# A change to a kernel

A Trainium2 kernel in raw Bass. Each change is traced through the code before it is run; then its result is given, and at the end why.

## The inputs

From the reference program:

~~~python
D_MODEL = 1024
BATCH = 1
SEQ = 512
DEPTH = 1
DEC_BATCH = 8
DEC_SEQ = 8
PAST_LEN = 4096
PAGE_SIZE = 128
RET_HEADS = 4
RET_DK = 128
RET_DV = 128
GLA_HEADS = 4
GLA_DK = 64
GLA_DV = 128
GLA_GATE_RANK = 16
GLA_GATE_NORM = 16.0
CHUNK = 64
ROPE_BASE = 10000.0
N_EXPERTS = 64
TOP_K = 8
N_GROUPS = 8
TOPK_GROUPS = 4
EXPERT_FF = 256
SHARED_FF = 256
ROUTED_SCALE = 2.5
MOE_BLOCK = 128
EPS = 1e-6
RET_QK_W = RET_HEADS * RET_DK
RET_V_W = RET_HEADS * RET_DV
GLA_QK_W = GLA_HEADS * GLA_DK
GLA_V_W = GLA_HEADS * GLA_DV
MIX_W = RET_V_W + GLA_V_W
IN_WIDTHS = (RET_QK_W, RET_QK_W, RET_V_W, RET_V_W,
             GLA_QK_W, GLA_QK_W, GLA_V_W, GLA_V_W, GLA_GATE_RANK)
IN_W = sum(IN_WIDTHS)
IN_SPLITS = tuple(int(s) for s in np.cumsum(IN_WIDTHS)[:-1])
kernel_name = "hybrid_retention_gla_moe_step"
_drawn_inputs = setup_inputs
def setup_inputs(seed: int = 0) -> dict:
    key = jax.random.key(seed)
    ks = jax.random.split(key, 32)
    f32 = jnp.float32
    def nrm(k, shape, scale):
        return jax.random.normal(k, shape, f32) * scale
    L = DEPTH
    D = D_MODEL
    return {
        "x_prompt": nrm(ks[0], (BATCH, SEQ, D), 1.0),
        "x_sample": nrm(ks[1], (DEC_BATCH, DEC_SEQ, D), 1.0),
        "state_ret": nrm(ks[2], (L, DEC_BATCH, RET_HEADS, RET_DK, RET_DV), 0.5),
        "state_gla": nrm(ks[3], (L, DEC_BATCH, GLA_HEADS, GLA_DK, GLA_DV), 1.0),
        "c_prompt": nrm(ks[4], (BATCH, D), 1.0),
        "c_sample": nrm(ks[5], (DEC_BATCH, D), 1.0),
        "w_ada": nrm(ks[6], (L, D, 6 * D), 0.2 * D ** -0.5),
        "b_ada": nrm(ks[7], (L, 6 * D), 0.02),
        "norm_pre_mix": 1.0 + nrm(ks[8], (L, D), 0.05),
        "norm_post_mix": 1.0 + nrm(ks[9], (L, D), 0.05),
        "norm_pre_ffn": 1.0 + nrm(ks[10], (L, D), 0.05),
        "norm_post_ffn": 1.0 + nrm(ks[11], (L, D), 0.05),
        "w_in": nrm(ks[12], (L, D, IN_W), D ** -0.5),
        "gla_gate_up": nrm(ks[13], (L, GLA_GATE_RANK, GLA_QK_W), GLA_GATE_RANK ** -0.5),
        "gla_gate_bias": nrm(ks[14], (L, GLA_QK_W), 0.1),
        "ret_norm_w": 1.0 + nrm(ks[15], (L, RET_HEADS, RET_DV), 0.05),
        "ret_norm_b": nrm(ks[16], (L, RET_HEADS, RET_DV), 0.02),
        "gla_norm_w": 1.0 + nrm(ks[17], (L, GLA_HEADS, GLA_DV), 0.05),
        "w_out": nrm(ks[18], (L, MIX_W, D), MIX_W ** -0.5),
        "w_router": nrm(ks[19], (L, D, N_EXPERTS), D ** -0.5),
        "router_bias": nrm(ks[20], (L, N_EXPERTS), 0.01),
        "w_exp_gate": nrm(ks[21], (L, N_EXPERTS, D, EXPERT_FF), D ** -0.5),
        "w_exp_up": nrm(ks[22], (L, N_EXPERTS, D, EXPERT_FF), D ** -0.5),
        "w_exp_down": nrm(ks[23], (L, N_EXPERTS, EXPERT_FF, D), EXPERT_FF ** -0.5),
        "w_sh_gate": nrm(ks[24], (L, D, SHARED_FF), D ** -0.5),
        "w_sh_up": nrm(ks[25], (L, D, SHARED_FF), D ** -0.5),
        "w_sh_down": nrm(ks[26], (L, SHARED_FF, D), SHARED_FF ** -0.5),
    }
def setup_inputs(seed=0):
    import zlib
    import numpy as np
    out = dict(_drawn_inputs(seed))
    spreads = {}
    factors = {'norm_post_mix': 6.328,
     'norm_pre_ffn': 2.808,
     'norm_post_ffn': 8.0,
     'ret_norm_w': 6.888,
     'ret_norm_b': 8.0,
     'gla_norm_w': 5.802}
    for name, (base, spread) in spreads.items():
        noise = np.random.default_rng([zlib.crc32(name.encode()), seed]).standard_normal(out[name].shape)
        drawn = base * np.exp(spread * noise) if base else spread * noise
        out[name] = jnp.asarray(drawn.astype(out[name].dtype))
    for name, factor in factors.items():
        out[name] = (out[name] * factor).astype(out[name].dtype)
    return out
~~~

## The kernel

This version passes the check below. Parts that the changes do not touch are left out, as marked.

~~~python
import concourse.bass as bass
from concourse import mybir
from concourse.alu_op_type import AluOpType as ALU
from contextlib import ExitStack
import numpy as np
F32 = mybir.dt.float32
F32R = mybir.dt.float32r
BF16 = mybir.dt.bfloat16
I32 = mybir.dt.int32
U32 = mybir.dt.uint32
ACT = mybir.ActivationFunctionType
AX = mybir.AxisListType
P = 128
D = 1024
KT = D // P
SEQ, SB, SS = 512, 8, 8
NS = SB * SS
N = SEQ + NS
PT = SEQ // P
NT = PT + 1
ROWS = [P] * PT + [NS]
H, DK, GK, DV, RANK = 4, 128, 64, 128, 16
# ... lines 23 to 39 left out
NCOND = 1 + SB
# ... lines 41 to 64 left out
for _n, _w in [("ident", P), ("selp", P), ("sels", NS), ("ones", P), ("before", P), ("maskg", P), ("gmid", P), ("gcum", P), ("gend", P),
               ("gmid_s", NS), ("gcum_s", NS), ("gend_s", NS), ("maskg_s", NS), ("chunk", 2), ("chunk_s", SB),
               ("dret", H * SEQ), ("dret_s", H * NS), ("cos", NT * 64), ("sin", NT * 64), ("kpow", NT * H),
               ("qpow_s", H * NS), ("seq_cols", SB * NS), ("seq_rows", SB),
# ... lines 69 to 73 left out
PROJ0 = MOD0 + 6 * D
WORK0 = PROJ0 + NT * IN_W
HT0 = WORK0 + 10752
ST0 = HT0 + KT * N
ARENA_W = ST0 + 6 * D
RING_AT = [WORK0, ST0]
GU_AT = [WORK0, ST0, PROJ0, PROJ0 + NT * D]
W_COLS = (2 * KT * FF, FK * D)
def _constants():
# ... lines 83 to 104 left out
    gates(NS, SS, "_s")
# ... lines 106 to 109 left out
    put("dret_s", np.stack([np.where((t >= j) & (t // SS == j // SS), np.float64(g) ** np.maximum(t - j, 0), 0) * scale
# ... lines 111 to 113 left out
    pos = np.concatenate([np.arange(SEQ), np.tile(PAST + np.arange(SS), SB), np.zeros(P - NS)]).astype(np.float32)
# ... lines 115 to 119 left out
    for h, g in enumerate(GAMMA):
        for n in range(PT):
            kp[:, n, h] = np.float64(g) ** (SEQ - 1 - (n * P + i)) * scale
        kp[:NS, PT, h] = np.float64(g) ** (SS - 1 - np.arange(NS) % SS) * scale
        qp[:, h, :] = np.float64(g) ** (np.arange(NS) % SS + 1)
    put("kpow", kp)
    put("qpow_s", qp)
    put("seq_cols", np.broadcast_to(np.arange(NS)[None, None, :] // SS == np.arange(SB)[None, :, None], (P, SB, NS)))
    put("seq_rows", np.arange(NS)[:, None] // SS == np.arange(SB)[None, :])
    put("selp", np.tile(np.eye(CG)[:, [0] * P], (4, 1)))
    put("sels", np.tile(np.arange(CG)[:, None] == 1 + np.arange(NS)[None, :] // SS, (4, 1)))
    put("upto", np.arange(E)[:, None] <= np.arange(E)[None, :])
    put("count", np.broadcast_to(i[None, :], (P, P)))
    put("slot_of", np.broadcast_to(np.arange(T)[None, :] * SPREAD % T, (P, T)))
# ... lines 134 to 137 left out
def hybrid_step(nc, x_prompt, x_sample, state_ret, state_gla, c_prompt, c_sample, w_ada, b_ada, norm_pre_mix,
                norm_post_mix, norm_pre_ffn, norm_post_ffn, w_in, gla_gate_up, gla_gate_bias, ret_norm_w,
                ret_norm_b, gla_norm_w, w_out, w_router, router_bias, w_exp_gate, w_exp_up, w_exp_down, w_sh_gate,
                w_sh_up, w_sh_down, consts, y_prompt, y_sample, ret_p, gla_p, ret_s, gla_s, mod_rows, h2_rows, expert_rows, kept_rows):
    ctx = ExitStack()
    with ctx:
        def sb(name, shape, dt=F32):
            return ctx.enter_context(nc.sbuf_tensor(name, shape, dt))
        def sem(name):
            return ctx.enter_context(nc.semaphore(name))
# ... lines 148 to 154 left out
        w_hi = [over_arena("w_hi0", WORK0 + KT * GW, [P, KT, GW]), over_arena("w_hi1", ST0, [P, KT, GW])]
        w_lo = [over_arena("w_lo0", WORK0 + 2 * KT * GW, [P, KT, GW]), over_arena("w_lo1", ST0 + KT * GW, [P, KT, GW])]
# ... lines 157 to 163 left out
        POS0 = PROJ0 + 10 * D
# ... lines 165 to 172 left out
        def region(at, *dims, rows=P, start=0):
            n = int(np.prod(dims))
            v = arena[start:start + rows, at:at + n]
            if len(dims) == 2:
                return v.rearrange("p (a b) -> p a b", a=dims[0])
            if len(dims) == 3:
                return v.rearrange("p (a b c) -> p a b c", a=dims[0], b=dims[1])
            if len(dims) == 4:
                return v.rearrange("p (a b c d) -> p a b c d", a=dims[0], b=dims[1], c=dims[2])
            return v
        def K(name, rows=P):
# ... lines 184 to 186 left out
        proj = region(PROJ0, NT, IN_W)
        hT = region(HT0, KT, N)
        cond = region(_consts["dret"][0] + D, D, rows=NCOND)
        w_mod1 = [region(PROJ0 + 2 * D * k, 4, 512) for k in range(KT)]
        norm_mix = region(PROJ0 + 2 * D * KT, D)
        mod1 = region(ST0, 512)
        mod1_bias = region(ST0 + 2 * D, 4, 512, rows=1)
# ... lines 194 to 200 left out
        bc1 = [region(PROJ0 + n * IN_W + IN_W - D, D) for n in range(4)]
        x_tile = [region(at, D) for at in (WORK0 + 7200, WORK0 + 7200 + D, WORK0 + 7200 + 2 * D, ST0 + 4800, MOD0 + KT * N)]
# ... lines 203 to 207 left out
        rstd = sb("rstd", [P, 4, NT])
        minus_half = sb("minus_half", [P, 16])
        square_junk = region(_consts["dret"][0], D)
        sq_junk2 = region(PROJ0 + 6 * D, D)
        bc2_tmp = region(PROJ0 + 5 * D, D)
        s0_ret = region(ST0, SB, H, DV)
        s0_gla = region(ST0 + SB * H * DV, SB, HP, DV)
        gate_up = sb("gate_up", [RANK, GK_W])
        gate_bias = sb("gate_bias", [P, GK_W])
        head_w = region(_consts["dret"][0], 3, RET_W)
        head_mu = sb("head_mu", [P, H])
        head_ss = sb("head_ss", [P, NT, 2 * H])
        head_rs = sb("head_rs", [P, NT, 2 * H])
        rot = region(WORK0 + 8192, 4, 2 * H * 64)
        qkT = region(HT0, 2 * H, N)
        pr = region(WORK0 + 2048, 2, 1280)
        PR_OFF = [0, 512, 896, 1152]
        pr_s = region(WORK0 + 4608, NS, rows=NS)
        qm_r = region(WORK0 + 4672, SB, NS)
        qg_r = region(WORK0 + 5184, NS)
        v_by_seq = region(WORK0 + 5248, SB, DV, rows=NS)
        ret_out = region(WORK0 + 6272, H, DV)
        gated = [region(at, 2, GK_W) for at in (WORK0, WORK0 + 512, WORK0 + 1024, WORK0 + 1536, WORK0 + 10240)]
        glT = region(WORK0 + 2560, 3, HP, P)
        p_gla = region(WORK0 + 3328, H, P)
        s_gla = region(WORK0 + 3840, NCH + 1, HP, DV)
        z_buf = region(WORK0 + 6784, NT, GK_W)
        ex = region(WORK0 + 6784, 4, GK_W)
        softplus = region(WORK0 + 8064, NT, GK_W)
        ls_buf = softplus
        qm_g = region(WORK0 + 8192, HP, SB, NS)
        v_by_seq_g = region(_consts["dret"][0] + 3 * RET_W, SB // 2, DV, rows=NS)
        gaT = region(WORK0 + 9344, N, rows=RANK)
# ... lines 241 to 247 stand in the diff
        HB0 = XT0 + 4 * SPLIT * T + 4 * T
        h2_buf = region(HB0, 2, D)
        w_sh = region(MOD0, KT, 2 * FF)
        w_sh_down_buf = region(MOD0 + KT * 2 * FF, FK, D)
        assert HB0 + 2 * D <= WORK0
        w_router_buf = sb("w_router_buf", [P, KT, E])
        r_bias = sb("r_bias", [P, E])
        small_at = [_consts["dret"][0]]
        def small(*dims, rows=P):
            at = small_at[0]
            small_at[0] += int(np.prod(dims))
            assert small_at[0] <= _consts["dret"][0] + H * SEQ
            return region(at, *dims, rows=rows)
        scores, sel, sel2, zeros = small(NT, E), small(E), small(E), small(E)
        top8 = small(G, 8)
        gsc, gsc2 = small(TOPG + G), small(TOPG + G)
        m8 = small(8)
        taken, taken_far = small(NT, E), small(NT, E)
        weight = region(_consts["dret_s"][0] + 1008, NT, E)
        weight_left = region(_consts["dret_s"][0] + 1008 + NT * E, NT, E)
        assert 1008 + 2 * NT * E <= _consts["seq_rows"][0] - _consts["dret_s"][0]
        wsum = small(4)
        blocks_e = small(4, rows=E)
        in_reach = small(P, rows=E)
        rowf = small(5, P, rows=1)
        tab = region(_consts["before"][0] + P, 4, P, rows=1).bitcast(I32)
        act_rows = region(MOD0 + 2 * FK * D + 4 * FK * T, 2, FF)
        silu_g = region(MOD0 + 2 * FK * D + 4 * FK * T + 2 * FF, 2, FF)
        w_dn = [region(a + W_COLS[0], FK, D) for a in RING_AT]
        x_rows = region(HB0, 2, D)
# ... lines 278 to 289 left out
        ranks_low = [region(GU_AT[t % 3 if t < 3 else t - 3], 4, D) for t in range(NT)]
        ranks_mid = [region(a, 2, D) for a in (ST0 + D, WORK0 + D, WORK0 + W_COLS[0] + W_COLS[1], HT0, WORK0 + W_COLS[0])]
        ranks_high = [region(a, 2, D) for a in (ST0 + W_COLS[0], MOD0, MOD0 + 2 * D, _consts["dret"][0], HB0)]
        ffn_sum = [region(a, D) for a in (HB0 + 2 * D, POS0, _consts["dret_s"][0], WORK0, ST0)]
        assert HB0 + 3 * D <= WORK0 and POS0 + D <= XT0
        sq2 = region(WORK0 + 8 * D, D)
        bcg2 = [region(WORK0 + 9 * D, D), region(HT0 + 3 * D, D)]
        ps = ctx.enter_context(nc.psum_tensor("ps", [P, 8, 512], F32))
        s_const = sem("consts_in")
        s_cond = sem("cond_in")
        s_rows = sem("rows_in")
        s_small = sem("small_in")
        s_wada = [sem(f"w_ada_in{n}") for n in range(4)]
        s_ada = sem("w_ada_used")
        s_silu = sem("cond_silu")
        s_cT = sem("condT_psum")
        s_cTs = sem("condT_ready")
        s_mod = sem("mod_psum")
        s_mod_ev = sem("mod_rows_ready")
        s_fold = sem("mod_folded")
        s_bc = sem("bc_psum")
        s_bc_ev = sem("bc_ready")
        s_x = [sem("x_in0"), sem("x_in1")]
        s_ss = sem("square_sum")
        s_rs = sem("rstd_ready")
        s_h = sem("h_ready")
        s_tr = sem("h_transposed")
        s_hT = sem("hT_ready")
        s_win = sem("w_in_in")
        s_whi = sem("w_in_high_ready")
        s_wlo = sem("w_in_low_ready")
# ... lines 321 to 326 stand in the diff
        s_pj_ev = sem("proj_ready")
        s_st = sem("states_in_and_prompt_state_out")
        s_v = sem("vector_step")
        s_a = sem("scalar_step")
        s_g = sem("gpsimd_step")
        s_rot = sem("rotated")
        s_rtr = sem("qk_transposed")
        s_qkT = sem("qkT_ready")
        s_ks = sem("k_scaled")
        s_sc = sem("ret_scores")
        s_p = sem("ret_probs")
        s_ro = sem("ret_out_psum")
        s_roe = sem("ret_out_ready")
        s_rsc = sem("ret_s_scores")
        s_rp = sem("ret_s_probs")
        s_rso = sem("ret_s_out")
        s_rsoe = sem("ret_s_out_ready")
        s_vs = sem("v_by_seq_ready")
        s_rkv = sem("ret_kv")
        s_rkve = sem("ret_kv_added")
        s_rst = sem("ret_state_psum")
        s_rste = sem("ret_state_ready")
        s_gat = sem("gaT_psum")
        s_gate = sem("gaT_ready")
        s_z = sem("gate_psum")
        s_ze = sem("gate_logits")
        s_l = sem("softplus")
        s_ls = sem("log_gates")
        s_gx = sem("decay_psum")
        s_gxe = sem("decays")
# ... lines 357 to 374 left out
        s_mt = sem("mix_transposed")
# ... lines 376 to 383 left out
        s_h2 = sem("h2_ready")
# ... lines 385 to 434 left out
        s_out = sem("outputs_stored")
# ... lines 436 to 448 left out
        def _(sp):
# ... lines 450 to 462 left out
            sp.dma_start(norm_mix, norm_pre_mix[0:1, :].broadcast_to([P, D])).then_inc(s_rows, 16)
# ... lines 464 to 470 left out
                load_x(t)
            sp.wait_ge(s_cT, 1)
            sp.wait_ge(s_ss, NT)
            sp.dma_start(arena[:, FIRST_W:CONST_W], consts[:, FIRST_W:CONST_W]).then_inc(s_const, 16)
            sp.dma_start(gate_up[:, :], gla_gate_up[0]).then_inc(s_small, 16)
            sp.dma_start(gate_bias[:, :], gla_gate_bias[0:1, :].broadcast_to([P, GK_W])).then_inc(s_small, 16)
            sp.dma_start(w_router_buf[:, :, :], w_router[0].rearrange("(p k) e -> p k e", k=KT)).then_inc(s_small, 16)
            sp.dma_start(r_bias[:, :], router_bias[0:1, :].broadcast_to([P, E])).then_inc(s_small, 16)
            with sp.Fori(1, NG) as g:
                sp.wait_ge(s_wlo, g)
                sp.dma_start(w_in_buf, win[:, :, bass.ds(g * GW, GW)]).then_inc(s_win, 16)
            sp.wait_ge(s_pj, NG * NT)
            sp.dma_start(s0_ret, state_ret[0].rearrange("b h d v -> d b h v")).then_inc(s_st, 16)
            for h in range(H):
                sp.dma_start(s0_gla[(h % 2) * GK:(h % 2 + 1) * GK, :, h // 2, :],
                             state_gla[0, :, h].rearrange("b d v -> d b v")).then_inc(s_st, 16)
            for c in range(4):
                sp.dma_start(mod2_bias[c * CG:c * CG + 1], b_ada[0:1, 2 * D:6 * D].rearrange("a (g c n) -> a g c n", g=2, c=4)[:, :, c])\
                    .then_inc(s_rows, 16)
            for g, c, w in ((0, 0, norm_post_mix), (1, 0, norm_pre_ffn), (1, 2, norm_post_ffn)):
                for half in range(2):
                    sp.dma_start(mod2[(c + half) * CG:(c + half + 1) * CG, g], w[0:1, half * 512:half * 512 + 512].broadcast_to([CG, 512]))\
                        .then_inc(s_rows, 16)
            def load_mod2(i):
                if i >= 4:
                    sp.wait_ge(s_ada, KT + i - 3)
                g, k = i // KT, i % KT
                sp.dma_start(w_mod2[i % 4].rearrange("p c n -> p (c n)"),
                             w_ada[0, k * P:(k + 1) * P, 2 * D + g * 2 * D:4 * D + g * 2 * D]).then_inc(s_wada[i % 4], 16)
            def store_mod2(g):
# ... lines 501 to 506 stand in the diff
            load_mod2(1)
            sp.wait_ge(s_ro, 2)
            sp.wait_ge(s_rso, 2)
            load_mod2(2)
            sp.wait_ge(s_ro, H)
            sp.wait_ge(s_rso, H)
            load_mod2(3)
            sp.wait_ge(s_rste, 1)
            sp.dma_start(ret_p[0, 0].rearrange("h d v -> d h v"), ret_out).then_inc(s_st, 16)
            sp.wait_ge(s_rkve, 2 * H)
            sp.dma_start(ret_s[0].rearrange("b h d v -> d b h v"), s0_ret).then_inc(s_out, 16)
            for n, w in enumerate((ret_norm_w, ret_norm_b, gla_norm_w)):
                sp.dma_start(head_w[:, n], w.rearrange("a h v -> a (h v)").broadcast_to([P, RET_W])).then_inc(s_small, 16)
            for i in range(4, 12):
                load_mod2(i)
            sp.wait_ge(s_st, 16 * (2 + H))
            sp.wait_ge(s_gm, NT)
            load_w_out(6, 2)
            store_mod2(0)
            sp.wait_ge(s_out, 16)
            sp.wait_ge(s_mst, 16)
            sp.dma_start(bc2[:, 0:2].rearrange("p a (c n) -> p (a c) n", n=512), mod_row[0, 0:1].broadcast_to([P, 4, 512])).then_inc(s_bc2, 16)
            for i in range(12, 16):
                load_mod2(i)
            sp.wait_ge(s_sg, NCH)
            for h in range(H):
                sp.dma_start(gla_p[0, 0, h], s_gla[(h % 2) * GK:(h % 2 + 1) * GK, NCH, h // 2, :]).then_inc(s_out, 16)
            sp.wait_ge(s_go, PT)
            load_w_out(0, 2)
            sp.wait_ge(s_out, 16 * (1 + H))
            load_w_out(4, 2)
            sp.wait_ge(s_goe, NT)
            load_w_out(2, 2)
            store_mod2(1)
            sp.wait_ge(s_mst, 32)
            sp.dma_start(bc2[:, 2].rearrange("p (c n) -> p c n", n=512), mod_row[1, 0:1, 0:2].broadcast_to([P, 2, 512])).then_inc(s_bc2, 16)
            def load_x_again(t):
                if t >= 2:
                    sp.wait_ge(s_x1, t - 1)
                sp.dma_start(x_buf[0:ROWS[t], t % 2], tok_rows(x_prompt, x_sample, t)).then_inc(s_x[t % 2], 16)
            def store_h2(t):
                sp.wait_ge(s_h2, t + 1)
                sp.dma_start(h2_rows[t * P:t * P + ROWS[t], :], h2_buf[0:ROWS[t], t % 2]).then_inc(s_h2d[t % 2], 16)
            load_x_again(0)
            load_x_again(1)
            for n, w in enumerate((w_sh_gate, w_sh_up)):
# ... lines 553 to 574 stand in the diff
                yield kept_rows[first:first + SEQ, :].rearrange("(t p) d -> p t d", p=P), buf[:, 0:PT]
                yield kept_rows[first + SEQ:first + N, :], buf[0:NS, PT]
            def load_gate_up(j, b, wait):
                e = sp.value_load(tab[0:1, 2, bass.ds(j, 1)] if not isinstance(j, int) else tab[0:1, 2, j:j + 1],
                                  min_val=0, max_val=E - 1)
                if wait:
                    sp.wait_ge(s_gu, j - U + 1)
                gate = w_exp_gate[0, bass.ds(e, 1)].rearrange("a (p k) f -> (a p) k f", k=KT)
                up = w_exp_up[0, bass.ds(e, 1)].rearrange("a (p k) f -> (a p) k f", k=KT)
                sp.dma_start(w_gu[b][:, 0], gate).then_inc(s_wgu[b], 16)
                sp.dma_start(w_gu[b][:, 1], up).then_inc(s_wgu[b], 16)
            def load_down(j, b, wait):
                e = sp.value_load(tab[0:1, 2, bass.ds(j, 1)] if not isinstance(j, int) else tab[0:1, 2, j:j + 1],
                                  min_val=0, max_val=E - 1)
                if wait:
                    sp.wait_ge(s_dlo, j - RING + 1)
                down = w_exp_down[0, bass.ds(e, 1)].rearrange("a (p k) d -> (a p) k d", k=FK)
                sp.dma_start(w_dn[b % RING], down).then_inc(s_wdn[b % RING], 16)
            for rows, buf in kept(0, x1):
                sp.dma_start(rows, buf).then_inc(s_mst, 16)
            sp.wait_ge(s_wo, NT + 1)
            for n, w in enumerate((w_exp_gate, w_exp_up)):
# ... lines 597 to 602 stand in the diff
            load_gate_up(2, 2, False)
            sp.wait_ge(s_sye, NT)
            for rows, buf in kept(N, shared):
                sp.dma_start(rows, buf).then_inc(s_mst, 16)
            sp.wait_ge(s_mst, 32 + 64)
            load_gate_up(3, 3, False)
            sp.dma_start(bcg2[0].rearrange("p (c n) -> p c n", n=512), mod_row[1, 0:1, 2:4].broadcast_to([P, 2, 512])).then_inc(s_bcg, 16)
            for b in range(SB):
                sp.dma_start(bcg2[1][b * SS:(b + 1) * SS].rearrange("p (c n) -> p c n", n=512),
                             mod_row[1, 1 + b:2 + b, 2:4].broadcast_to([SS, 2, 512])).then_inc(s_bcg, 16)
            last = last_turn(sp)
            with sp.Fori(0, last) as i:
                for b in range(U):
                    load_gate_up(i * U + (U + b), b, True)
                    load_down(i * U + (b + RING), (b + RING) % U, True)
            by_rank = expert_rows.rearrange("(k n) d -> n k d", n=N)
            def rank_rows(to, first, k, t):
                sp.dma_start(to[0:ROWS[t], 0:k], by_rank[t * P:t * P + ROWS[t], first:first + k]).then_inc(s_yb[t], 16)
            load_down(last * U + RING, RING, True)
            sp.wait_ge(s_free, last * U + 2)
            for t in range(2):
                sp.wait_ge(s_gu, last * U + (t + 1))
                rank_rows(ranks_low[t], 0, 4, t)
            load_down(last * U + 3, 3, True)
            for t in range(2, NT):
                if t == 2:
                    sp.wait_ge(s_gu, last * U + 3)
                else:
                    sp.wait_ge(s_add, t - 2)
                rank_rows(ranks_low[t], 0, 4, t)
# ... lines 633 to 642 left out
            for n, t in enumerate(LAST_ORDER):
                sp.wait_ge(s_add, NT + n + 1)
                rank_rows(ranks_high[t], 6, 2, t)
                if n == 1:
                    for rows, buf in kept(0, x1):
                        sp.dma_start(buf, rows).then_inc(s_fx, 16)
            for n, t in enumerate(LAST_ORDER):
                sp.wait_ge(s_fin, n + 1)
                sp.dma_start(tok_rows(y_prompt, y_sample, t), ranks_high[t][0:ROWS[t], 1]).then_inc(s_out, 16)
            sp.wait_ge(s_out, 16 * (1 + 2 * H + NT))
        @block.gpsimd
        def _(g):
            steps = [0]
            def step(ins):
                steps[0] += 1
                ins.then_inc(s_g, 1)
                g.wait_ge(s_g, steps[0])
# ... lines 660 to 664 left out
            for t in range(NT):
                R = ROWS[t]
                g.wait_ge(s_ss, t + 1)
                inverse_root(rstd[0:R, 0, t:t + 1], ss[0:R, 0, t:t + 1], 1, D, s_rs)
# ... lines 669 to 672 left out
            for t in range(NT):
# ... lines 674 to 677 left out
                inverse_root(rstd[0:R, 1, t:t + 1], ss[0:R, 1, t:t + 1], 1, D, s_r1)
                g.wait_ge(s_q2, t + 1)
                inverse_root(rstd[0:R, 2, t:t + 1], ss[0:R, 2, t:t + 1], 1, D, s_r2)
# ... lines 681 to 696 left out
            g.wait_ge(s_h2, NT)
# ... lines 698 to 721 left out
            for n, t in enumerate(LAST_ORDER):
                R = ROWS[t]
                g.wait_ge(s_q3, n + 1)
                inverse_root(rstd[0:R, 3, t:t + 1], ss[0:R, 3, t:t + 1], 1, D, s_r3)
        @block.scalar
        def _(a):
            steps = [0]
            def step(ins):
                steps[0] += 1
                ins.then_inc(s_a, 1)
                a.wait_ge(s_a, steps[0])
# ... lines 733 to 788 left out
            def decays(t):
# ... lines 790 to 798 left out
                nc_, to = (2, dec[:, :, 2 * t:2 * t + 2]) if t < PT else (SB, dec_s)
# ... lines 800 to 843 left out
            for t in range(NT):
                R = ROWS[t]
                for half in range(2):
                    a.wait_ge(s_mt, 2 * t + half + 1)
# ... lines 848 to 864 left out
            def x1_squares(t):
# ... lines 866 to 868 left out
                a.activation(sq_junk2[0:R], x1[0:R, t], ACT.Square, accum_out=ss[0:R, 2, t:t + 1]).then_inc(s_q2, 1)
# ... lines 870 to 926 left out
            def gate_up_high(j, b, part, turns):
# ... lines 928 to 930 left out
                ks = slice(part * PART, (part + 1) * PART)
# ... lines 932 to 984 left out
        def _(v):
            steps = [0]
            def step(ins):
                steps[0] += 1
                ins.then_inc(s_v, 1)
                v.wait_ge(s_v, steps[0])
# ... lines 991 to 993 left out
            def hT_low_part(t):
                R = ROWS[t]
                for half in range(2):
                    v.wait_ge(s_hT, 2 * t + half + 1)
                    at = (slice(None), slice(4 * half, 4 * half + 4), slice(t * P, t * P + R))
# ... lines 999 to 1013 left out
            def modulate(t):
# ... lines 1015 to 1018 left out
                step(v.scalar_tensor_tensor(out=h, in0=h, scalar=rstd[0:R, 0, t:t + 1], in1=bc1[A][0:R], op0=ALU.mult, op1=ALU.mult))
# ... lines 1020 to 1033 left out
            def mod_fold(g):
                v.wait_ge(s_mod, g + 2)
                v.wait_ge(s_rows, 16 * 12)
                first, last = slice(0, 2 * CG), slice(2 * CG, P)
# ... lines 1038 to 1042 left out
            def rotate(t):
# ... lines 1044 to 1046 left out
                c = K("cos", R)[:, t * 64:(t + 1) * 64].unsqueeze(1).broadcast_to([R, 2 * H, 64])
                s = K("sin", R)[:, t * 64:(t + 1) * 64].unsqueeze(1).broadcast_to([R, 2 * H, 64])
# ... lines 1049 to 1064 left out
            for t in range(NT):
# ... lines 1066 to 1068 left out
                kp = K("kpow", R)[:, t * H:(t + 1) * H].unsqueeze(2).broadcast_to([R, H, DK])
# ... lines 1070 to 1073 left out
            def gate_logits():
                bias = gate_bias[:, :].unsqueeze(1).broadcast_to([P, 2, GK_W])
# ... lines 1076 to 1080 left out
            def log_gates():
                v.wait_ge(s_l, 2)
                for part in ((slice(0, P), slice(0, PT)), (slice(0, NS), PT)):
# ... lines 1084 to 1094 left out
            for h in range(H):
# ... lines 1096 to 1111 left out
                step(v.tensor_tensor(qm_r, qg_r.unsqueeze(1).broadcast_to([P, SB, NS]),
                                     K("seq_cols").rearrange("p (b n) -> p b n", b=SB), ALU.mult))
                mark(v.tensor_tensor(pr_s, ps[0:NS, 2, DV:DV + NS], K("dret_s", NS)[:, h * NS:(h + 1) * NS], ALU.mult), s_rp, h + 1)
                mark(v.tensor_tensor(v_by_seq,
                                     proj[0:NS, PT, C_RV + h * DV:C_RV + (h + 1) * DV].unsqueeze(1).broadcast_to([NS, SB, DV]),
                                     K("seq_rows", NS).unsqueeze(2).broadcast_to([NS, SB, DV]), ALU.mult), s_vs, h + 1)
# ... lines 1118 to 1122 left out
                for half in range(2):
                    v.wait_ge(s_rkv, 2 * h + half + 1)
                    st = s0_ret[:, half * 4:half * 4 + 4, h, :]
                    mark(v.scalar_tensor_tensor(out=st, in0=st, scalar=float(np.float32(GAMMA[h] ** SS)),
# ... lines 1127 to 1130 left out
            def centre(t):
# ... lines 1132 to 1135 left out
                mark(v.tensor_tensor(o, o, head_mu[0:R].unsqueeze(2).broadcast_to([R, H, DV]), ALU.subtract), s_nq, t + 1)
# ... lines 1137 to 1140 left out
            def heads(t):
# ... lines 1142 to 1145 left out
                for n, (at, gate) in enumerate(((C_RQ, C_RG), (C_GO, C_GG))):
                    o = proj[0:R, t, at:at + RET_W]
                    o3 = o.rearrange("p (h v) -> p h v", h=H)
                    step(v.tensor_tensor(o3, o3, head_rs[0:R, t, n * H:(n + 1) * H].unsqueeze(2).broadcast_to([R, H, DV]), ALU.mult))
# ... lines 1150 to 1155 left out
            def v_of_state(i):
# ... lines 1157 to 1159 left out
                mark(v.tensor_tensor(v_by_seq_g, proj[0:NS, PT, C_GV + h * DV:C_GV + (h + 1) * DV].unsqueeze(1).broadcast_to([NS, SB // 2, DV]),
                                     K("seq_rows", NS)[:, half * 4:half * 4 + 4].unsqueeze(2).broadcast_to([NS, SB // 2, DV]), ALU.mult), s_gvs, i + 1)
            def state_step(i):
                h, half = i // 2, i % 2
                rows, hp = slice((h % 2) * GK, (h % 2 + 1) * GK), h // 2
                st = s0_gla[rows, half * 4:half * 4 + 4, hp, :]
                step(v.tensor_tensor(st, st, dec_s[rows, hp, half * 4:half * 4 + 4].unsqueeze(2).broadcast_to([GK, 4, DV]), ALU.mult))
# ... lines 1167 to 1171 left out
            for t in range(NT):
# ... lines 1173 to 1178 left out
                for odd in range(2):
                    o = v.tensor_tensor(p_gla[0:R, odd:H:2, 0:R],
                                        ps[0:R, GS_BANK[odd]].rearrange("p (h r) -> p h r", h=H)[:, odd:H:2, 0:R],
                                        m.unsqueeze(1).broadcast_to([R, HP, R]), ALU.mult)
# ... lines 1183 to 1186 left out
                if t < PT:
                    for c in range(2):
                        n = 2 * t + c
                        v.wait_ge(s_kv, n + 1)
                        for hh in range(2):
                            rows = slice(hh * GK, (hh + 1) * GK)
                            for hp in range(HP):
                                o = v.scalar_tensor_tensor(
                                    out=s_gla[rows, n + 1, hp], in0=s_gla[rows, n, hp], scalar=dec[rows, hp, n:n + 1],
                                    in1=ps[rows, 6, (2 * hp + hh) * DV:(2 * hp + hh + 1) * DV], op0=ALU.mult, op1=ALU.add)
                                if hh == 1 and hp == HP - 1:
                                    mark(o, s_sg, n + 1)
                                else:
                                    step(o)
                    if t == 2:
                        mod_fold(0)
                    if t:
                        heads(t - 1)
                else:
                    v.wait_ge(s_gte, 2 * NT)
                    for hp in range(HP):
                        mark(v.tensor_tensor(qm_g[:, hp], glT[:, 2, hp, 0:NS].unsqueeze(1).broadcast_to([P, SB, NS]),
                                             K("seq_cols").rearrange("p (b n) -> p b n", b=SB), ALU.mult), s_qm, hp + 1)
                    heads(t - 1)
            head_squares(PT)
            mod_fold(1)
            v_of_state(0)
            heads(PT)
            v.wait_ge(s_go, NT)
            step(v.memset(taken[:, PT, :], 0.0))
            step(v.memset(weight[:, PT, :], 0.0))
            step(v.memset(info_tab[:, :], 0.0))
            inf = info_tab[:, :].rearrange("p (e t c) -> p e t c", e=ECOL, t=NT)
            for c, name in enumerate(("tok_high", "tok_low")):
                step(v.tensor_copy(inf[:, 0:E, :, c], K(name).unsqueeze(1).broadcast_to([P, E, NT])))
            step(v.memset(zeros[:, :], 0.0))
            step(v.memset(gsc[:, 0:TOPG], 1.0e30))
# ... lines 1224 to 1254 stand in the diff
                up = slice(0, P) if t < PT else slice(NS, 2 * NS)
                mark(v.tensor_tensor(sh_act[0:R, t].rearrange("q (k p) -> q k p", k=FK),
                                     sh_silu[0:R, t % 2].rearrange("q (p k) -> q k p", k=FK),
                                     ps[up, SGU_BANK[t % 2], FF:2 * FF].rearrange("q (p k) -> q k p", k=FK), ALU.mult), s_sm, t + 1)
            def route(t):
                R = ROWS[t]
                v.wait_ge(s_sig, t + 1)
                sc, se = scores[0:R, t], sel[0:R]
                step(v.tensor_tensor(se, sc, r_bias[0:R], ALU.add))
                for n in range(G):
                    step(v.max(out=top8[0:R, n], in_=se[:, n * 8:(n + 1) * 8]))
                step(v.tensor_tensor(gsc[0:R, TOPG:], top8[0:R, :, 0], top8[0:R, :, 1], ALU.add))
                step(v.max(out=m8[0:R], in_=gsc[0:R]))
                step(v.match_replace(out=gsc2[0:R], in_to_replace=m8[0:R], in_values=gsc[0:R], imm_value=-1.0e30))
                step(v.tensor_tensor(gsc2[0:R, TOPG:], gsc2[0:R, TOPG:], gsc[0:R, TOPG:], ALU.not_equal))
                gm = gsc2[0:R, TOPG:].unsqueeze(2).broadcast_to([R, G, E // G])
                se3 = se.rearrange("p (g n) -> p g n", g=G)
                step(v.tensor_tensor(se3, se3, gm, ALU.mult))
                step(v.tensor_scalar(gsc2[0:R, TOPG:], gsc2[0:R, TOPG:], 1.0e30, -1.0e30, ALU.mult, ALU.add))
                step(v.tensor_tensor(se3, se3, gm, ALU.add))
                step(v.max(out=m8[0:R], in_=se))
                step(v.match_replace(out=sel2[0:R], in_to_replace=m8[0:R], in_values=se, imm_value=-3.0e38))
                tk = taken[0:R, t]
                step(v.tensor_tensor(tk, sel2[0:R], se, ALU.not_equal))
                step(v.tensor_tensor(sel2[0:R], sc, tk, ALU.mult))
                step(v.tensor_reduce(wsum[0:R, 0:1], sel2[0:R], AX.X, ALU.add))
                step(v.reciprocal(wsum[0:R, 1:2], wsum[0:R, 0:1]))
                step(v.tensor_scalar(weight[0:R, t], sel2[0:R], wsum[0:R, 1:2], SCALE, ALU.mult, ALU.mult))
                step(v.tensor_tensor_scan(sel2[0:R], tk, zeros[0:R], 0.0, ALU.add, ALU.add))
                mark(v.tensor_scalar(inf[0:R, 0:E, t, 2], sel2[0:R], -1.0, None, ALU.add), s_tk, t + 1)
            for t in range(NT):
                for i in ((0, 1), (2, 3), (4, 5), (6, 7), ())[t]:
                    state_step(i)
                    if i + 1 < 2 * H:
                        v_of_state(i + 1)
                if t == 1:
                    v.wait_ge(s_mt, 2 * NT)
                    step(v.memset(pos_tab[:, :], -FAR))
# ... lines 1293 to 1300 stand in the diff
            shared_act(1)
            route(4)
            shared_act(2)
            piece = [inf[:, 0:E, :, 3 + c].rearrange("p e t -> p t e") for c in range(3)]
            step(v.tensor_scalar(taken_far[:, :, :], taken[:, :, :], FAR, -FAR, ALU.mult, ALU.add))
            step(v.tensor_copy(piece[0], weight[:, :, :]))
            step(v.tensor_tensor(weight_left[:, :, :], weight[:, :, :], piece[0], ALU.subtract))
            v.wait_ge(s_pos, 1)
            cnt, nb = blocks_e[:, 0:1], blocks_e[:, 1:2]
            step(v.tensor_copy(cnt, ps[0:E, 4, NT * E:NT * E + 1]))
            step(v.tensor_scalar(chunks_used[:, 1:], chunk_at[0:E, 1:], cnt, 0.0, ALU.add, ALU.is_gt))
            step(v.tensor_reduce(nb, chunks_used[:, 1:], AX.X, ALU.add))
            mark(v.tensor_scalar(nb, nb, 1.0, None, ALU.add), s_blk, 1)
            step(v.tensor_tensor(taken_far[:, :, :], taken_far[:, :, :],
                                 ps[:, 4, 0:NT * E].rearrange("p (t e) -> p t e", t=NT), ALU.add))
            pt = pos_tab[:, :].rearrange("p (c e t) -> p c e t", c=MAXC, e=ECOL)
            step(v.tensor_copy(piece[1], weight_left[:, :, :]))
            v.wait_ge(s_pos, 2)
            step(v.tensor_copy(blocks_e[:, 2:3], ps[0:E, 7, 300:301]))
            mark(v.tensor_scalar(in_reach[:, :], K("count", E), blocks_e[:, 2:3], None, ALU.is_ge), s_blk, 2)
            for t in range(NT):
                step(v.tensor_tensor(pt[:, :, 0:E, t], taken_far[:, t].unsqueeze(1).broadcast_to([P, MAXC, E]),
                                     chunk_at[:, :].unsqueeze(2).broadcast_to([P, MAXC, E]), ALU.add))
            v.wait_ge(s_pos, 3)
            e_row, c_row, n_row = rowf[:, 0], rowf[:, 1], rowf[:, 2]
            step(v.tensor_copy(e_row, ps[0:1, 7, 0:P]))
            step(v.tensor_tensor(c_row, K("count", 1), ps[0:1, 7, P:2 * P], ALU.subtract))
            step(v.tensor_scalar(c_row, c_row, float(MAXC - 1), None, ALU.min))
            step(v.scalar_tensor_tensor(out=c_row, in0=c_row, scalar=float(ECOL), in1=e_row, op0=ALU.mult, op1=ALU.add))
            step(v.tensor_scalar(tab[:, 0], c_row, float(NT), None, ALU.mult))
            step(v.tensor_scalar(tab[:, 1], e_row, float(NT * INFO), None, ALU.mult))
# ... lines 1332 to 1338 left out
            def slots(j, b):
# ... lines 1340 to 1344 left out
                v.tensor_tensor(onehot[:, b % 2], K("slot_of").unsqueeze(1).broadcast_to([P, NT, T]),
                                pos_tab[:, bass.ds(col, NT)].unsqueeze(2).broadcast_to([P, NT, T]),
# ... lines 1347 to 1374 left out
            def gate_up_low(j, b, part):
                v.wait_ge(s_ghi, j * 2 + (part + 1))
                ks = slice(part * PART, (part + 1) * PART)
# ... lines 1378 to 1442 left out
            def normalised(n, t):
                R, y = ROWS[t], ranks_high[t][0:ROWS[t]]
                v.wait_ge(s_r3, n + 1)
                step(v.scalar_tensor_tensor(out=y[:, 1], in0=y[:, 0], scalar=rstd[0:R, 3, t:t + 1], in1=bcg2[t // PT][0:R],
                                            op0=ALU.mult, op1=ALU.mult))
                v.wait_ge(s_fx, 32)
                mark(v.tensor_tensor(y[:, 1], y[:, 1], x1[0:R, t], ALU.add), s_fin, n + 1)
# ... lines 1450 to 1453 left out
            v.wait_ge(s_bcg, 16 * (1 + SB + 2))
# ... lines 1455 to 1462 left out
        def _(pe):
# ... lines 1464 to 1478 left out
            def broadcast(col, sample, bank):
                sel_rows = K("sels" if sample else "selp")
                R = NS if sample else P
                for half in range(2):
                    rows = slice((2 * col + half) * CG, (2 * col + half) * CG + NCOND)
# ... lines 1484 to 1512 left out
            def project(g, b, t):
                pe.wait_ge(s_pj_ev, g * NT + (t + 1))
                cols = slice(t * P, t * P + ROWS[t])
# ... lines 1516 to 1575 left out
            def decay_products(t):
# ... lines 1577 to 1586 left out
                nc_ = 2 if t < PT else SB
# ... lines 1588 to 1591 left out
            for h in range(H):
# ... lines 1593 to 1626 left out
                for b in range(SB):
                    o = pe.matmul(ps[0:NS, 2, 0:DV], qm_r[:, b], s0_ret[:, b, h], start=False, stop=(b == SB - 1))
# ... lines 1629 to 1641 left out
            for t in range(NT):
# ... lines 1643 to 1656 left out
                for h in range(H):
                    rows, hp = slice((h % 2) * GK, (h % 2 + 1) * GK), h // 2
                    o = pe.matmul(ps[0:R, GS_BANK[h % 2], h * P:h * P + R], glT[rows, 1, hp, 0:R], glT[rows, 0, hp, 0:R], start=True, stop=True)
                o.then_inc(s_gs, 1)
                if t < PT:
                    for c in range(2):
# ... lines 1663 to 1665 left out
                        crow = slice(c * CH, (c + 1) * CH)
# ... lines 1667 to 1682 left out
                for h in range(H):
                    rows, hp = slice((h % 2) * GK, (h % 2 + 1) * GK), h // 2
# ... lines 1685 to 1693 left out
                    else:
                        for b in range(SB):
                            o = pe.matmul(out, qm_g[rows, hp, b], s0_gla[rows, b, hp], start=False, stop=(b == SB - 1))
# ... lines 1697 to 1708 left out
            def mixed_transposed(t):
                pe.wait_ge(s_nd, t + 1)
                transpose_rows(lambda k: proj[0:ROWS[t], t, (C_RQ + k * P) if k < 4 else (C_GO + (k - 4) * P):
                                              (C_RQ + k * P + P) if k < 4 else (C_GO + (k - 4) * P + P)],
                               t, 4, s_mt, s_mte, 2)
# ... lines 1714 to 1733 left out
            def h2_transposed(t):
                pe.wait_ge(s_h2, t + 1)
# ... lines 1736 to 1872 left out
            def gate_up_mm(j, b):
# ... lines 1874 to 1877 left out
                for part in range(2):
                    pe.wait_ge(s_glo, j * 2 + (part + 1))
                    for k in range(part * PART, (part + 1) * PART):
                        cols = slice((k % PART) * T, (k % PART + 1) * T)
# ... lines 1882 to 1937 left out
def kernel(**inputs):
# ... lines 1939 to 1952 left out
    outs = [("y_prompt", (1, SEQ, D)), ("y_sample", (SB, SS, D)), ("ret_prompt", (1, 1, H, DK, DV)),
            ("gla_prompt", (1, 1, H, GK, DV)), ("ret_sample", (1, SB, H, DK, DV)), ("gla_sample", (1, SB, H, GK, DV))]
    for name, shape in outs:
        args.append(nc.dram_tensor("out_" + name, shape, F32, kind="ExternalOutput").ap())
    args.append(nc.dram_tensor("mod_rows", (2 * P, 512), F32, kind="Internal").ap())
# ... lines 1958 to 1963 left out
~~~

## The check

Each version is built for the chip and then run in the instruction-level simulator with its race detector on. The run must end, and the outputs must be finite and agree with the reference within bounds. A version can fail by a data race, a semaphore race, a deadlock, NaN or inf, wrong values, a read of memory that it has not written, or a refusal by the build. The simulator fills memory that was never written with NaN and refuses most reads of bytes that still belong to an earlier tile.

## Change 1, to the kernel above

~~~diff
--- before.py
+++ after.py
@@ -241,7 +241,8 @@
         dec = region(WORK0 + 9856, HP, NCH)
         dec_s = sb("dec_s", [P, HP, SB])[:, :, :]
         w_out_buf = region(WORK0, KT, D)
-        bc2 = region(ST0, 6, D)
+        bc2 = region(ST0, 3, D)
+        bc2_sample = region(PROJ0 + 7 * D, 3, D)
         x1 = region(PROJ0, NT, D)
         shared = region(PROJ0 + 5 * D, NT, D)
         x_raw = region(XT0 + 4 * SPLIT * T, 2, 2, T)
@@ -321,6 +322,7 @@
         s_hTl = sem("hT_low_ready")
         s_mst = sem("mod_rows_stored")
         s_bc2 = sem("modulation_again_in")
+        s_bc2s = sem("sample_modulation_again_in")
         s_bcg = sem("last_gate_and_shared_rows_in")
         s_fx = sem("residual_rows_in")
         s_pj = sem("proj_psum")
@@ -501,6 +503,7 @@
                 sp.wait_ge(s_fold, 3 + g)
                 sp.dma_start(mod_rows[g * P:(g + 1) * P, :], mod2[:, g]).then_inc(s_mst, 16)
             mod_row = mod_rows.rearrange("(g c r) n -> g r c n", g=2, c=4)
+            mod_all = mod_rows.rearrange("(c r) n -> r c n", c=8)
             def load_w_out(k, n):
                 sp.dma_start(w_out_buf[:, k:k + n], w_out[0, k * P:(k + n) * P].rearrange("(k p) n -> p k n", p=P)).then_inc(s_wout, 16)
             load_mod2(0)
@@ -553,22 +556,19 @@
                 sp.dma_start(w_sh[:, :, n * FF:(n + 1) * FF],
                              w[0].rearrange("(p k) f -> p k f", k=KT)).then_inc(s_rows, 16)
             sp.dma_start(w_sh_down_buf, w_sh_down[0].rearrange("(p k) d -> p k d", k=FK)).then_inc(s_rows, 16)
+            sp.wait_ge(s_mt, 6)
+            for b in range(SB):
+                sp.dma_start(bc2_sample[b * SS:(b + 1) * SS].rearrange("p a (c n) -> p (a c) n", n=512),
+                             mod_all[1 + b:2 + b, 0:6].broadcast_to([SS, 6, 512])).then_inc(s_bc2s, 16)
             load_x_again(2)
             store_h2(0)
             load_x_again(3)
             store_h2(1)
+            load_x_again(4)
             sp.wait_ge(s_gkve, 2 * H)
             for h in range(H):
                 sp.dma_start(gla_s[0, :, h].rearrange("b d v -> d b v"),
                              s0_gla[(h % 2) * GK:(h % 2 + 1) * GK, :, h // 2, :]).then_inc(s_out, 16)
-            load_x_again(4)
-            sp.wait_ge(s_out, 16 * (1 + 2 * H))
-            for b in range(SB):
-                rows = slice(b * SS, (b + 1) * SS)
-                sp.dma_start(bc2[rows, 3:5].rearrange("p a (c n) -> p (a c) n", n=512), mod_row[0, 1 + b:2 + b].broadcast_to([SS, 4, 512]))\
-                    .then_inc(s_bc2, 16)
-                sp.dma_start(bc2[rows, 5].rearrange("p (c n) -> p c n", n=512), mod_row[1, 1 + b:2 + b, 0:2].broadcast_to([SS, 2, 512]))\
-                    .then_inc(s_bc2, 16)
             for t in range(2, NT):
                 store_h2(t)
             def kept(first, buf):
@@ -597,6 +597,7 @@
                 sp.dma_start(w_gu[0][:, n], w[0, 0:1].rearrange("a (p k) f -> (a p) k f", k=KT)).then_inc(s_wgu[0], 16)
             sp.dma_start(w_dn[0], w_exp_down[0, 0:1].rearrange("a (p k) d -> (a p) k d", k=FK)).then_inc(s_wdn[0], 16)
             sp.wait_ge(s_tab, 1)
+            sp.wait_ge(s_out, 16 * (1 + 2 * H))
             load_gate_up(1, 1, False)
             load_down(1, 1, False)
             sp.wait_ge(s_mst, 32 + 32)
@@ -1224,31 +1225,34 @@
             v.wait_ge(s_bc2, 32)
             def residual(t):
                 R = ROWS[t]
-                o = 0 if t < PT else 3
+                rows = bc2 if t < PT else bc2_sample
                 if t == PT:
-                    v.wait_ge(s_bc2, 16 * (2 + 2 * SB))
+                    v.wait_ge(s_bc2s, 16 * SB)
                 v.wait_ge(s_r1, t + 1)
                 v.wait_ge(s_x[t % 2], 16 * (t // 2 + 1 + (NT + 1 - t % 2) // 2))
                 if t < PT:
                     step(v.scalar_tensor_tensor(out=x1[0:R, t].rearrange("p (c n) -> p c n", c=2),
                                                 in0=ps[0:R, 2 * (t % 2):2 * (t % 2) + 2], scalar=rstd[0:R, 1, t:t + 1],
-                                                in1=bc2[0:R, o].rearrange("p (c n) -> p c n", c=2), op0=ALU.mult, op1=ALU.mult))
+                                                in1=rows[0:R, 0].rearrange("p (c n) -> p c n", c=2), op0=ALU.mult, op1=ALU.mult))
                 else:
                     for half in range(2):
                         c = slice(half * 512, half * 512 + 512)
                         step(v.scalar_tensor_tensor(out=x1[0:R, t, c], in0=ps[half * NS:(half + 1) * NS, half], scalar=rstd[0:R, 1, t:t + 1],
-                                                    in1=bc2[0:R, o, c], op0=ALU.mult, op1=ALU.mult))
+                                                    in1=rows[0:R, 0, c], op0=ALU.mult, op1=ALU.mult))
                 mark(v.tensor_tensor(x1[0:R, t], x1[0:R, t], x_buf[0:R, t % 2], ALU.add), s_x1, t + 1)
+            def second_norm(t):
+                R = ROWS[t]
+                rows = bc2 if t < PT else bc2_sample
                 v.wait_ge(s_r2, t + 1)
                 if t >= 2:
                     v.wait_ge(s_h2t, 2 * (t - 1))
                     v.wait_ge(s_h2d[t % 2], 16 * (t // 2))
                 tmp = bc2_tmp[0:R]
-                step(v.scalar_tensor_tensor(out=tmp, in0=x1[0:R, t], scalar=rstd[0:R, 2, t:t + 1], in1=bc2[0:R, o + 2],
+                step(v.scalar_tensor_tensor(out=tmp, in0=x1[0:R, t], scalar=rstd[0:R, 2, t:t + 1], in1=rows[0:R, 2],
                                             op0=ALU.mult, op1=ALU.mult))
                 mark(v.tensor_tensor(h2_buf[0:R, t % 2].rearrange("q (k p) -> q k p", k=KT),
                                      tmp.rearrange("q (p k) -> q k p", k=KT),
-                                     bc2[0:R, o + 1].rearrange("q (p k) -> q k p", k=KT), ALU.add), s_h2, t + 1)
+                                     rows[0:R, 1].rearrange("q (p k) -> q k p", k=KT), ALU.add), s_h2, t + 1)
             def shared_act(t):
                 R = ROWS[t]
                 v.wait_ge(s_ssi, t + 1)
@@ -1293,8 +1297,11 @@
                     for c in range(MAXC):
                         step(v.memset(chunk_at[:, c:c + 1], -float(c * T)))
                 residual(t)
-                if t in (2, 3):
-                    route(t - 2)
+                if t == PT:
+                    route(1)
+                second_norm(t)
+                if t == 2:
+                    route(0)
             route(2)
             shared_act(0)
             route(3)
~~~

### Trace

1. The diff in order.
 - `bc2` shrinks from 6 to 3 rows at ST0. `bc2_sample = region(PROJ0 + 7 * D, 3, D)` is new.
 - New semaphore `s_bc2s`, and new DRAM view `mod_all` of `mod_rows`.
 - SP gains a wait on `s_mt` 6 and eight DMAs into `bc2_sample`. `load_x_again(4)` moves ahead of the `s_gkve` wait. The `s_out` wait and 16 old DMAs go.
 - SP gains `wait_ge(s_out, 16 * (1 + 2 * H))` before `load_gate_up(1, 1, False)`.
 - Vector: `residual` splits into `residual` and `second_norm`, and sample rows come from `bc2_sample` behind `s_bc2s`. `route(1)` moves from the end of t=3 to between `residual(4)` and `second_norm(4)`.

2. Contents of the new loads. `mod_rows` has 256 rows; with c=8, r is 32, so `mod_all[1+b, c]` is row 32c+1+b. The old view gave 128g+32c+1+b. Chunks 0..5 are therefore g=0 c=0..3 and g=1 c=0,1, the same six pieces in the same order. The destination `[8, 3, (2 512)]` becomes `[8, 6, 512]`, which matches `broadcast_to([SS, 6, 512])`. Eight blocks of 8 rows fill partitions 0..63, all that R=64 reads. Rows 0, 1 and 2 keep the roles of `o`, `o + 1` and `o + 2`.

3. Is the DRAM source complete? SP passed `sp.wait_ge(s_mst, 32)` after `store_mod2(1)`, and both stores add 16 each, so both groups have landed before these loads issue. The Trainium skill's DMA page says a dependent DMA needs the full completion count of the first; that wait supplies it.

4. Footprint of `bc2_sample`: columns 7168..10240 from PROJ0. IN_W is 512*4+256*2+512*2+16 = 3600. Tile 1 of `proj` is 3600..7200 and tile 2 is 7200..10800. The new buffer touches the last 32 columns of tile 1 (gates and gate-rank columns) and most of tile 2. Tiles 0, 3 and 4 are not touched.

5. Does anything still read tiles 1 and 2 when the DMAs issue? Scalar waits `s_mt, 2 * t + half + 1`, so value 6 means both halves of tiles 0, 1 and 2 are transposed. `mixed_transposed(t)` first does `pe.wait_ge(s_nd, t + 1)`, so the head normalisation of tile 2, its last printed Vector work, is finished. The gated-attention matmuls on tiles 1 and 2 come earlier in the PE stream, and the skill's PSUM page says matmuls start and complete in program order. The gate-rank columns of tile 1 were consumed before the decays existed. The wait orders the write after all these reads.

6. Neighbours in the same area. `x1` is 0..5120, `bc2_tmp` 5120..6144 and `sq_junk2` 6144..7168, which ends exactly where the new buffer starts. POS0 is 10240, exactly where it ends. `shared` is 5120..10240, so `shared[2..4]` covers the new buffer. Could a `shared` tile be written before `second_norm(4)` reads? The shared product needs `sh_act`, marked in `shared_act(0)`, which Vector issues after `route(2)`, itself after `second_norm(4)`; the many `step` waits of `route(2)` lie between. So shared outputs come after the last read. Some other region declarations are left out; nothing printed places another buffer there.

7. What did the old `s_out` wait protect? `s0_gla` starts at ST0+4096 and old `bc2` rows 4 and 5 lay over it. New `bc2` ends at ST0+3072, inside `s0_ret`, whose store is closed by `sp.wait_ge(s_out, 16)` before the first `bc2` load. The next printed writers of the `s0_gla` columns are `load_down(1, 1, False)`, into `w_dn[1]` at ST0+4096, and later loads. The moved wait stands just before it. Count: ret_s 1, gla_p 4, gla_s 4, so 9*16 = 144 = `16 * (1 + 2 * H)`, and no other `s_out` DMA has issued by then. The value needs all nine.

8. `load_gate_up(1, 1, False)` overwrites ST0..ST0+4096, which holds `bc2`. It sits behind `s_tab` 1, which follows routing of every tile and hence all `second_norm` calls. That ordering is unchanged.

9. Semaphore counts. `s_bc2` now gets just 32, and the printed wait asks 32. `s_bc2s` gets 8*16 = 128 and the only wait is `16 * SB` = 128. No partial value is waited for. A leftover wait on the old 288 in an omitted line cannot be checked; the printed one is replaced.

10. Can the SP wait on `s_mt` 6 deadlock? Before it, `load_x_again(0)`, `load_x_again(1)` and the w_sh loads are issued. Tile 2's transposes need `s_nd` 3, produced before Vector enters the residual loop, and evacuation by Scalar. The wait is likely met.

11. `load_x_again(4)` earlier: it waits `s_x1` 3, set by `residual(2)`, which needs x tile 2, loaded two calls before. Its slot 0 was last read by `residual(2)`, so overwriting is ordered. `residual(2)` does not need `s_gkve` 8 or a store behind this point. The `s_gkve` wait then needs `state_step(6)` and `state_step(7)` at t=3, likely reached since `second_norm(2)` needs from SP only `s_h2d[0]` 16 from `store_h2(0)`, already issued.

12. Last trips: `second_norm(3)` needs `s_h2d[1]` 16 from `store_h2(1)`. `second_norm(4)` needs `s_h2d[0]` 32, from `store_h2(2)`, which follows the gla_s stores without waiting on them. The x count for t=4 is 16*(2+1+3) = 96, as before.

13. Vector reordering. For t=0..2 the sequence is identical, with `route(0)` still after the norm of tile 2. The only swap is `route(1)` with `residual(4)`. `route(1)` needs `s_sig` 2, which formerly had to arrive before `residual(4)`, so it cannot depend on it. Could `residual(4)` depend on `s_tk` 2? Only if an engine that it waits on, such as PE, Scalar or GpSimd, waits for that first. Those lines are left out, and the printed consumers of the routing masks (`s_pos` counts) cover all tiles after route(4). `s_tk` is still marked 1,2,3,4,5 in order. The scratch `sel`, `sel2` and `gsc` are not used by `residual`.

14. Splitting the function loses no wait: `s_r2`, `s_h2t` and `s_h2d` stay in `second_norm`, and `rows` is recomputed there. Operands keep shapes and partition starts, all SBUF plus the same PSUM slice, so legality is unchanged.

15. The riskiest new access is the DMA write of `bc2_sample` over `proj` tiles 1 and 2, closed by `sp.wait_ge(s_mt, 6)`. Next is the reuse of `s0_gla` space, closed by the moved `s_out` wait. The residual risk is a hidden `s_tk` dependency or a hidden buffer at the new place. No fault follows from the printed lines, so the forecast is a pass.

Verdict before the run: it passes the check (chance of passing: 87 in 100).

### Result

The version passed the check. It also gave the right result on a Trainium2 chip.

## Why change 1 passed

A near version failed with a semaphore race:

~~~text
SemaphoreRace: DVE (I-2226) waits for semaphore $129 modulation_again_in >= 32, which can be met by SP (I-175) (incremented it to 32) and also by SP (I-189) (incremented it to 160): on hardware the wait may pass after either.
~~~

From that version to this one:

~~~diff
--- before.py
+++ after.py
@@ -323,4 +323,5 @@
         s_mst = sem("mod_rows_stored")
         s_bc2 = sem("modulation_again_in")
+        s_bc2s = sem("sample_modulation_again_in")
         s_bcg = sem("last_gate_and_shared_rows_in")
         s_fx = sem("residual_rows_in")
@@ -559,5 +560,5 @@
             for b in range(SB):
                 sp.dma_start(bc2_sample[b * SS:(b + 1) * SS].rearrange("p a (c n) -> p (a c) n", n=512),
-                             mod_all[1 + b:2 + b, 0:6].broadcast_to([SS, 6, 512])).then_inc(s_bc2, 16)
+                             mod_all[1 + b:2 + b, 0:6].broadcast_to([SS, 6, 512])).then_inc(s_bc2s, 16)
             load_x_again(2)
             store_h2(0)
@@ -1227,5 +1228,5 @@
                 rows = bc2 if t < PT else bc2_sample
                 if t == PT:
-                    v.wait_ge(s_bc2, 16 * (2 + SB))
+                    v.wait_ge(s_bc2s, 16 * SB)
                 v.wait_ge(s_r1, t + 1)
                 v.wait_ge(s_x[t % 2], 16 * (t // 2 + 1 + (NT + 1 - t % 2) // 2))
~~~

The easiest thing to break was the count on `s_bc2`. Vector's `v.wait_ge(s_bc2, 32)` stands for the two prompt loads into `bc2`.

In the kernel before the change, the sample loads also incremented `s_bc2`, but they came after `load_x_again(2)`. Its `sp.wait_ge(s_x1, t - 1)` is met only once `residual(0)` has run, which is after Vector's wait. The change issues the sample loads before `load_x_again(2)`, behind `sp.wait_ge(s_mt, 6)`. Nothing printed makes that wait depend on Vector having passed the wait for 32.

The near version still incremented `s_bc2` there. Its message names this: the wait for 32 can be met by SP (I-175), which brought the count to 32, or by SP (I-189), which brought it to 160, that is 16 * (2 + 8).

The passing version sends the eight sample loads to `s_bc2s`. `s_bc2` then ends at 32 and `s_bc2s` at 128, and `v.wait_ge(s_bc2s, 16 * SB)` asks for all of it.

The deciding rule, that a wait must not be reachable through an increment that it did not count and that is ordered neither after the wait nor after the increments it counted, rests on the message. The Trainium skill's page on DMA bandwidth and descriptors adds that DMAs in flight on one semaphore can fill a count before the first has landed. The near version on a chip: not run.

The trace in hindsight. The forecast was right. Step 9 decided it: `s_bc2` totals 32, `s_bc2s` totals 128, and each wait asks for the full total. It did not ask what a shared semaphore would do once the loads moved ahead of the `s_x1` wait, and the last step ranked other accesses as riskier. Step 6 is false in saying that nothing printed places another buffer there: `w_mod1`, `bc1` and the `w_gu` slot at `GU_AT[3]` (`PROJ0 + NT * D`) also reach into columns 7168..10240. The first two belong to the work before `proj` is filled, and `load_gate_up(3, 3, False)` stands behind `sp.wait_ge(s_sye, NT)`, so they did no harm. Step 13 left a possible `s_tk` dependence to omitted lines, step 6 other buffers at the new place, and step 9 an old wait for 288. The run ended without deadlock or race, and the chip result was right, so no such fault showed in them. Step 8's claim about `s_tab` also rested on omitted lines.

To carry over. When a DMA is moved earlier past a wait, check whether that wait also kept its increment behind an earlier, lower wait on the same semaphore. If so, check that the increment is still ordered after that lower wait or after the increments it counts, or that it now goes to a semaphore where only the full total is awaited.
